# A change to a kernel

A Trainium2 kernel in raw Bass. Each change is traced through the code before it is run; then its result is given, and at the end why.

## The inputs

From the reference program:

~~~python
D_MODEL = 1024
BATCH = 1
SEQ = 256
DEPTH = 2
GRID_W = 64
CTX_LEN = 256
HEAD_DIM = 64
ATTN_WIDTH = D_MODEL // 2
N_Q_HEADS = ATTN_WIDTH // HEAD_DIM
N_KV_HEADS = 2
Q_GROUP = N_Q_HEADS // N_KV_HEADS
KV_WIDTH = N_KV_HEADS * HEAD_DIM
ATTN_SCALE = HEAD_DIM ** -0.5
Q_BLOCK = 128
ROPE_THETA = 10000.0
POOL_WINDOWS = (2, 4, 8, 16)
POOL_WIDTH = D_MODEL - ATTN_WIDTH
POOL_GROUP_DIM = POOL_WIDTH // len(POOL_WINDOWS)
IN_A_WIDTH = ATTN_WIDTH + 2 * KV_WIDTH + POOL_WIDTH
OUT_A_WIDTH = ATTN_WIDTH + POOL_WIDTH
CHUNK = 128
GMLP_WIDTH = D_MODEL
GMLP_GROUPS = 8
GMLP_GROUP_DIM = GMLP_WIDTH // GMLP_GROUPS
D_FF = 2816
N_MOD = 9
EPS = 1e-6
N_EVEN = (DEPTH + 1) // 2
N_ODD = DEPTH // 2
CHUNK_2 = 64
ROPE_BASE = 10000.0
RET_HEADS = 4
RET_DIM = 128
RET_VDIM = 128
ATT_HEADS = 8
ATT_DIM = 64
ATT_LEFT_CHUNKS = 8
REL_CLIP = 128
REL_SIZE = CHUNK_2 - 1 + REL_CLIP + 1
SB_HEADS = 16
SB_DIM = 64
SB_BLOCK = 128
N_EXPERTS = 16
N_GROUPS = 4
TOP_K = 2
D_EXPERT = 512
def setup_inputs(seed=0):
    out = dict(first_inputs(seed))
    for name, value in second_inputs(seed + 1).items():
        if name != "x":
            out[name + "_2"] = value
    return out
def setup_inputs(seed=0):
    import zlib
    import numpy as np
    out = dict(_drawn_inputs(seed))
    spreads = {}
    factors = {'qk_norm_g': 5.309,
     'norm1_g_2': 4.371,
     'att_q_norm_g_2': 5.34,
     'att_k_norm_g_2': 7.848,
     'att_rel_bias_2': 3.883}
    for name, (base, spread) in spreads.items():
        noise = np.random.default_rng([zlib.crc32(name.encode()), seed]).standard_normal(out[name].shape)
        drawn = base * np.exp(spread * noise) if base else spread * noise
        out[name] = __import__('jax').numpy.asarray(drawn.astype(out[name].dtype))
    for name, factor in factors.items():
        out[name] = (out[name] * factor).astype(out[name].dtype)
    return out
~~~

## The kernel

This version passes the check below. Parts that the changes do not touch are left out, as marked.

~~~python
from contextlib import ExitStack
import numpy as np
import concourse.bass as bass
from concourse import mybir
ALU = mybir.AluOpType
ACT = mybir.ActivationFunctionType
AX = mybir.AxisListType
F32 = mybir.dt.float32
F32R = mybir.dt.float32r
P = 128
D = 1024
KT = D // P
S = 256
# ... lines 14 to 18 left out
EPS = 1e-6
WINDOWS = (2, 4, 8, 16)
CH = 64
NE, NG, DE = 16, 4, 512
ET = DE // P
REL = 192
BIG = 1e30
# ... lines 26 to 31 stand in the diff
MOD_TILES = 30 * KT
N_FIRST, N_DUAL = 2, 3
ROW_TILE0 = (N_FIRST + N_DUAL) * KT
N_ROWS = 25
DOWN_ROWS = {0: (15, KT), 1: (15 + KT, 2)}
N_ROWS_C = 13
UNITS = (
    ("mod", N_FIRST * 4), ("up0", FT), ("down0", KT), ("a_in", 5), ("a_out", 4),
    ("up1", FT), ("down1", KT), ("up2", FT), ("down2", KT), ("c_in", 8), ("c_out", 4),
    ("up3", FT), ("down3", KT), ("e_in", 14), ("e_out", 4), ("moe0", NE * 6),
    ("o_in", 12), ("o_out", 4), ("moe1", NE * 6),
)
UNIT0 = {}
_u = 0
for _name, _n in UNITS:
    UNIT0[_name] = _u
# ... lines 48 to 56 left out
LIN0 = {"a_in": 0, "a_out": 5, "c_in": 9, "c_out": 17, "e_in": 21, "e_out": 35, "o_in": 39, "o_out": 51}
# ... lines 58 to 94 left out
FFNS = ((0, 0, 2), (2, 0, 8), (3, 72, 2), (5, 72, 8))
# ... lines 96 to 142 left out
    before = np.concatenate([strict, np.ones((P, P)), strict], 1)
    t["before"], t["after"] = before, (before - 1.0) * BIG
    return np.concatenate([np.asarray(t[k], np.float32).reshape(P, n) for k, n in _TABS], 1)
class Line:
    def __init__(self, eng, sem):
        self.eng, self.sem, self.n = eng, sem, 0
    def __call__(self, instruction):
        instruction.then_inc(self.sem, 1)
        self.n += 1
    def wait(self):
        self.eng.wait_ge(self.sem, self.n)
def repeat(eng, n, step, body, peel=0, tail=0):
# ... lines 155 to 167 left out
def wait(eng, sem, value):
    if not isinstance(value, int) or value > 0:
        eng.wait_ge(sem, value)
def row(ap, i):
    return ap[:, bass.ds(i, 1), :].rearrange("p a n -> p (a n)")
def program(nc, x_in, cols_in, tabs_in, pool_w_in, w_sp_in, b_sp_in, router_in, router_b_in, rel_in,
            mod_w, mod_dual, mod_rows, up_w, down_w, lin_w, moe_w, ext_dram, out):
    with ExitStack() as ctx:
        def sb(name, shape):
            return ctx.enter_context(nc.sbuf_tensor(name, shape, F32))
        def sem(name):
            return ctx.enter_context(nc.semaphore(name))
        def rounded(name, at, shape):
            return nc.alloc_sbuf_tensor_at(name, shape, F32R, offset=at)
# ... lines 182 to 187 stand in the diff
        h_parts = rounded("h_parts", H_at, [P, KT, 2 * S])
        H_LOW, H_HIGH = h_parts[:, :, 0:S], h_parts[:, :, S:2 * S]
        G_at = -(-nc.sbuf_base // 32) * 32
        G = sb("G", [P, FT, 2 * S])
        SG_at = -(-nc.sbuf_base // 32) * 32
        SG = sb("SG", [P, 4, BANK])
        CAT_at = -(-nc.sbuf_base // 32) * 32
# ... lines 195 to 213 left out
        rt, rs = roots[:, 0, :], roots[:, 1, :]
        cond_rows = sb("cond_rows", [P, N_ROWS, KT])
        over = ctx.enter_context(nc.sbuf_tensor("over", [1, 1], mybir.dt.int32))
        small = sb("small", [P, 64])
        eps = sb("eps", [P, 1])
        work = sb("work", [P, 24, 32])
# ... lines 220 to 225 stand in the diff
        act_line, dve_line = sem("act_line"), sem("dve_line")
        cond_ready, mods_ready = sem("cond_ready"), sem("mods_ready")
        rows_full = [sem(f"rows_full{k}") for k in range(4)]
        acc_steps, colsum_done, rows_taken = sem("acc_steps"), sem("colsum_done"), sem("rows_taken")
        sq_ready, ms_psum, rt_ready, xn_ready, h_ready = (
            sem(n) for n in ("sq_ready", "ms_psum", "rt_ready", "xn_ready", "h_ready"))
        silu_ready, g_ready, x_updated = sem("silu_ready"), sem("g_ready"), sem("x_updated")
        lin_ready = sem("lin_ready")
        hsq_ready, hms_psum, hrt_ready, hn_ready = (
            sem(n) for n in ("hsq_ready", "hms_psum", "hrt_ready", "hn_ready"))
        rot_psum, rot_ready = sem("rot_psum"), sem("rot_ready")
        pool_psum, pool_ready, poolw_psum = sem("pool_psum"), sem("pool_ready"), sem("poolw_psum")
        at_scores, at_max, at_exp, at_probs, at_tpsum, at_tready, at_out, at_kept = (
            sem(n) for n in ("at_scores", "at_max", "at_exp", "at_probs", "at_tpsum", "at_tready",
                             "at_out", "at_kept"))
        cat_ready = sem("cat_ready")
        v_sums, v_ready, sv_psum = sem("v_sums"), sem("v_ready"), sem("sv_psum")
        re_scores, re_decayed, re_out, re_kept = (
            sem(n) for n in ("re_scores", "re_decayed", "re_out", "re_kept"))
        sb_scores, sb_z, sb_zs, sb_log, sb_l, sb_lm, sb_sums, sb_w, sb_a, sb_out, sb_kept = (
            sem(n) for n in ("sb_scores", "sb_z", "sb_zs", "sb_log", "sb_l", "sb_lm", "sb_sums", "sb_w",
                             "sb_a", "sb_out", "sb_kept"))
        ro_psum, ro_scores, ro_masks, ro_ranks, ro_listed = (
            sem(n) for n in ("ro_psum", "ro_scores", "ro_masks", "ro_ranks", "ro_listed"))
        ht_psum, ht_ready, ht_low = sem("ht_psum"), sem("ht_ready"), sem("ht_low")
        w_high, w_low = sem("w_high"), sem("w_low")
        mo_sel, mo_gpsum, mo_ghigh, mo_gathered, mo_tpsum, mo_tready, mo_silu, mo_g = (
            sem(n) for n in ("mo_sel", "mo_gpsum", "mo_ghigh", "mo_gathered", "mo_tpsum", "mo_tready",
                             "mo_silu", "mo_g"))
        mo_gtpsum, mo_gthigh, mo_gtready, mo_yhigh, mo_y = (
            sem(n) for n in ("mo_gtpsum", "mo_gthigh", "mo_gtready", "mo_yhigh", "mo_y"))
        y_psum = sem("y_psum")
        rest = [{n: sem(f"rest{l}_{n}") for n in ("full0", "full1", "full2", "full3", "unit", "tpsum", "t",
                                                  "bpsum", "b", "silu", "weighted", "g")} for l in range(2)]
        dual_full = [sem(f"dual_full{k}") for k in range(2)]
        hr_ready, hb_psum = sem("hr_ready"), sem("hb_psum")
        dual_steps, dual_summed, scales_ready = sem("dual_steps"), sem("dual_summed"), sem("scales_ready")
        h_high, h_low = sem("h_high"), sem("h_low")
        stored, eps_ready = sem("stored"), sem("eps_ready")
        def tab(name):
            return tabs[:, TAB[name]]
        def col(name):
            return cols[:, COL[name]]
# ... lines 269 to 274 stand in the diff
        g_parts = rounded("g_parts", G_at, [P, FT, 2 * S])
        UP_HIGH = [g_parts[:, KT * i:KT * (i + 1), S:2 * S] for i in range(2)]
        IN_HIGH = [rounded(f"IN_HIGH{i}", G_at + (7168 + UW * i) * 4, [P, UW])[:, :] for i in range(2)]
        def by_tile(ap):
            return ap.rearrange("p (k c) -> p k c", k=KT)
        def scratch(at, *shape):
# ... lines 281 to 302 left out
        WIDE = GROUP * CAP
        HTH = rounded("HTH", CAT_at, [P, TT, D])
        HTL = (rounded("HTL0", CB_at + KT * WIDE * 4, [P, D]), rounded("HTL1", late_at + KT * WIDE * 4, [P, D]))
# ... lines 306 to 310 left out
        GXH, GXL = (rounded(name, G_at + (at + i * ET * CAP) * 4, [P, ET * CAP]) for i, name in enumerate(("GXH", "GXL")))
# ... lines 312 to 314 left out
        GATE, GT = sg_flat[:, 0:DE], sg_flat[:, DE:2 * DE]
# ... lines 316 to 319 left out
        def w_high_tiles(i):
            return (W_FLAT[i % 3][:, :].rearrange("p (k c) -> p k c", k=KT) if i % 3 < 2 else H_HIGH)
# ... lines 322 to 329 left out
            if not before.startswith("down"):
                return G[:, d, 0:N]
            return CAT[:, d, :] if N == S else SG[:, d, :] if d < 4 else cat_flat[:, (d - 4) * N:(d - 3) * N]
        def mean_squares(n):
            return PS[:, 0 if NORMS[n][5].startswith("moe") else 7, 0:NORMS[n][0]]
        block = ctx.enter_context(nc.Block())
# ... lines 336 to 341 stand in the diff
                return w[bass.ds(i, 1)].rearrange("a p n -> p (a n)")
            def stream(name, n, w, first, width=UW, peel=0):
                u0 = UNIT0[name]
                repeat(sp, n, SLOTS, lambda g, s, i: load(u0 + s, g, 1, i + (u0 + 1), width,
                                                          source(w, i + first)), peel)
            def up(f):
                lead, first = 2, UNIT0[f"up{f}"]
                for i in range(lead):
                    load(first + i, 0, 0, first + i + 1, UW, source(up_w, FT * f + i))
                for n, j0, rows, row0, dual in ups(f):
                    def body(g, s, i):
                        if not (isinstance(i, int) and j0 + i + lead >= FT):
                            load(first + lead + j0 + s, g, 0, i + (first + lead + j0 + 1), UW,
                                 source(up_w, i + (FT * f + j0 + lead)))
                        for k in dual_chunks(dual, s):
                            q = g * KT + k
                            wait(sp, dual_steps, q * 2 - 2)
                            sp.dma_start(DUAL_W[:, k % 2, :], source(mod_dual, q)).then_inc(dual_full[k % 2], 16)
                        for r, k in chunks(rows, s):
                            q = g * (KT * rows) + (KT * (row0 + r) + k)
                            wait(sp, acc_steps, q - 3)
                            sp.dma_start(ROWS_W[:, k % 4, :], source(mod_rows, q)).then_inc(rows_full[k % 4], 16)
                    repeat(sp, n, 4, body, peel=1 if f == 0 else 0)
            def down(f):
                u0, lead = UNIT0[f"down{f}"], 2
                r0, n_rows = DOWN_ROWS.get(f, (0, 0))
                if not n_rows:
                    stream(f"down{f}", KT, down_w, KT * f, FT * P)
                    return
                for i in range(lead):
                    load(u0 + i, 0, 0, u0 + i + 1, FT * P, source(down_w, KT * f + i))
                for i in range(KT):
                    if i + lead < KT:
                        load(u0 + i + lead, 0, 0, u0 + i + lead + 1, FT * P, source(down_w, KT * f + i + lead))
                    for k in range(KT if i < n_rows else 0):
# ... lines 377 to 382 stand in the diff
                sp.wait_ge(ro_listed, l + 1)
                with sp.If(sp.value_load(over[0:1, 0:1], min_val=0, max_val=1) > 0):
                    sp.wait_ge(unit_done, u0 + NE * 6)
                    def body(g, s, i):
                        wait(sp, sems["unit"], i - 3)
                        sp.dma_start(ring[:, s, 0:UW], source(moe_w, i + NE * 6 * l)).then_inc(sems[f"full{s}"], 16)
                    repeat(sp, NE * 6, SLOTS, body, peel=1)
                    sp.wait_ge(sems["unit"], NE * 6)
            stream("mod", N_FIRST * 4, mod_w, 0, peel=1)
            up(0)
            down(0)
            stream("a_in", 5, lin_w, LIN0["a_in"])
            stream("a_out", 4, lin_w, LIN0["a_out"])
            up(1)
            down(1)
            up(2)
            down(2)
            stream("c_in", 8, lin_w, LIN0["c_in"])
            stream("c_out", 4, lin_w, LIN0["c_out"])
            up(3)
# ... lines 403 to 413 stand in the diff
            sp.wait_ge(stored, 16)
        @block.tensor
# ... lines 416 to 422 stand in the diff
                    for k in range(KT):
                        last = mm(PS[:, 6, 2 * (ct + c):2 * (ct + c) + 2], w[:, k, c * P:(c + 1) * P],
                                  cond[:, k, 0:2], start=(k == 0), stop=(k == KT - 1))
                last.then_inc(unit_done, 1)
            def first_mods():
                u0 = UNIT0["mod"]
                pe.wait_ge(cond_ready, 1)
                for i in range(N_FIRST * 4):
# ... lines 431 to 433 left out
                    arrived(u0 + i)
                    mod_unit(u0 + i, 2 * i)
# ... lines 436 to 453 left out
            def norm(n):
                N = NORMS[n][0]
# ... lines 456 to 459 left out
            def up(f):
                N = NORMS[FFNS[f][0]][0]
# ... lines 462 to 464 left out
                for n, j0, rows, row0, dual in ups(f):
                    def body(g, s, i):
# ... lines 467 to 469 left out
                        else:
                            pe.wait_ge(w_low, i + (SPLIT0[f"up{f}"] + j0 + 1))
                        wait(pe, g_ready, i + (FT * f + j0 - depth + 1))
                        w = slot(u)
                        for h in range(2):
                            dst = PS[:, 2 * (s % 2) + h, :] if N > S else PS[:, s % 4, h * S:(h + 1) * S]
                            for k in range(KT):
                                if isinstance(i, int) and i + j0 == 0 and h == 0:
                                    (h_arrived if N > S else h_split)(FFNS[f][0], k)
                                if N == S:
                                    high = UP_HIGH[s % 2][:, k, h * P:(h + 1) * P]
                                    low = by_tile(ring_low[:, u % SLOTS, 0:UW])[:, k, h * P:(h + 1) * P]
# ... lines 482 to 486 left out
                        last.then_inc(unit_done, 1)
# ... lines 488 to 495 left out
            def down(f):
                N = NORMS[FFNS[f][0]][0]
                sides, u0 = N // S, UNIT0[f"down{f}"]
# ... lines 499 to 501 left out
                def body(g, s, i):
# ... lines 503 to 507 left out
                    last.then_inc(unit_done, 1)
# ... lines 509 to 511 left out
            def in_products(name, i, s, dst, weights_move, at, first):
                slot_i = (UNIT0[name] + i) % SLOTS
                if name in SPLIT0:
                    high, low = by_tile(IN_HIGH[s % 2]), by_tile(ring_low[:, slot_i, 0:UW])
# ... lines 516 to 525 left out
            def in_arrived(name, unit, g, s, i):
                if name in SPLIT0:
                    pe.wait_ge(w_low, i + (SPLIT0[name] + unit + 1))
# ... lines 529 to 551 left out
            def out_proj(name):
                u0 = UNIT0[name]
# ... lines 554 to 623 left out
            def mixer_a():
                u0 = UNIT0["a_in"]
# ... lines 626 to 694 left out
            def mixer_o():
                by_features("o_in", 8, 0, 0, 8)
                by_tokens("o_in", 4, 8, 8)
                pe.wait_ge(lin_ready, LIN_TILE0["o_in"] + 12)
# ... lines 699 to 730 left out
            def moe(l):
                u0, v0, e0 = UNIT0[f"moe{l}"], SPLIT0[f"moe{l}"], NE * l
# ... lines 733 to 754 left out
                def gather(g, d, bank):
                    for t in range(TT):
                        low = HTL[t][:, d * P:(d + 1) * P]
                        for i, h in enumerate((HTH[:, t, d * P:(d + 1) * P], low)):
                            last = mm(PS[:, bank, 0:WIDE], h, LIST[g % 2][:, t, :], start=(t + i == 0), stop=(t + i == TT))
                    last.then_inc(mo_gpsum, 1)
                def turn_list(e):
                    words = LIST_WORDS[e // GROUP % 2][:, :, e % GROUP * CAP:(e % GROUP + 1) * CAP]
                    for t in range(TT):
                        tr(PS[0:CAP, 3, t * P:(t + 1) * P], words[:, t, :], tab("ident"))
                    for t in range(TT):
                        last = mm(PS[0:CAP, 3, S:S + 1], words[:, t, :], work[:, 22, t * NE + e:t * NE + e + 1],
                                  start=(t == 0), stop=(t == TT - 1))
                    last.then_inc(mo_tpsum, 1)
                def scatter(e):
                    pe.wait_ge(mo_y, 2 * (e0 + e) + 2)
                    pe.wait_ge(mo_tready, e0 + e + 1)
                    for d in range(KT):
                        for i, y in enumerate((YGH, YGL)):
                            mm(PS[:, 4 + d // 2, (d % 2) * S:(d % 2 + 1) * S], y[0:CAP, d * P:(d + 1) * P],
                               LIST_T[0:CAP, e % 2, :], start=(e == 0 and d % 2 == 0 and i == 0),
                               stop=(e == NE - 1 and d % 2 == 1 and i == 1), skip_group_check=True)
                pe.wait_ge(mo_sel, 4 * l + 1)
                for d in range(KT):
                    if d >= 3:
# ... lines 780 to 835 stand in the diff
                                for i, (x, w) in enumerate(((GXH, high), (GXH, low), (GXL, high))):
                                    last = mm(PS[0:CAP, n, :].rearrange("p (a c) -> p a c", a=2), x[:, part_g],
# ... lines 838 to 843 stand in the diff
            def rest_pass(l):
                sems = rest[l]
                with pe.If(pe.value_load(over[0:1, 0:1], min_val=0, max_val=1) > 0):
                    comb = work[:, 17, :].rearrange("p (t e) -> p t e", t=TT)
                    for t in range(TT):
                        last = tr(PS[0:NE, 1, t * P:(t + 1) * P], comb[:, t, :], tab("ident"))
# ... lines 850 to 860 left out
                    def body(g, s, e):
                        for f in range(ET):
                            u = 6 * s + f
                            pe.wait_ge(sems[f"full{u % SLOTS}"], g * 48 + 16 * (u // SLOTS + 1))
# ... lines 865 to 870 left out
                            last.then_inc(sems["unit"], 1)
                        for h in range(2):
                            u = 6 * s + 4 + h
                            pe.wait_ge(sems[f"full{u % SLOTS}"], g * 48 + 16 * (u // SLOTS + 1))
# ... lines 875 to 881 left out
                            last.then_inc(sems["unit"], 1)
# ... lines 883 to 911 left out
        def _(act):
            line = Line(act, act_line)
            af = act.activation
# ... lines 915 to 917 left out
            def norm(n):
                N, base, shift, _, _, before = NORMS[n]
                load_table(SQRT)
                for d in range(KT):
                    wait(act, x_updated, UPDATES[before] - (KT - 1 - d) * (N // S) if n else 0)
                    af(squares(n, d), X[:, d, 0:N], ACT.Square).then_inc(sq_ready, 1)
# ... lines 924 to 926 left out
                af(rt[:, 0:N], mean_squares(n), ACT.Sqrt, bias=eps[:, 0:1]).then_inc(rt_ready, 1)
                if n == 0:
                    act.wait_ge(scales_ready, 2)
                def high(d):
                    act.wait_ge(h_ready, H_TILE0[n] + d + 1)
                    af(H_HIGH[:, d, :], H[:, d, 0:S], ACT.Copy).then_inc(h_high, 1)
                for d in range(KT):
                    act.wait_ge(xn_ready, KT * n + d + 1)
                    for j in range(N // S):
                        h = H[:, d, j * S:(j + 1) * S]
                        af(h, h, ACT.Identity, scale=NA[:, n, j, d:d + 1],
                           bias=mod_col(base, shift, d, j)).then_inc(h_ready, 1)
                    if n in H_SPLIT0 and d:
                        high(d - 1)
                if n in H_SPLIT0:
# ... lines 942 to 948 stand in the diff
                u = UNIT0[f"up{f}"] + s
                act.wait_ge(full[u % SLOTS], g * 16 + 16 * (u // SLOTS + 1))
                act.wait_ge(unit_done, i + (UNIT0[f"up{f}"] - 1))
                af(UP_HIGH[s % 2], by_tile(ring[:, u % SLOTS, 0:UW]), ACT.Copy).then_inc(w_high, 1)
            def up(f):
                N = NORMS[FFNS[f][0]][0]
                for n, j0, _, _, _ in ups(f):
                    def body(g, s, i):
                        if f and not (isinstance(i, int) and i + j0 + 1 >= FT):
                            split(f, g, s + j0 + 1, i + (j0 + 1))
                        act.wait_ge(unit_done, i + (UNIT0[f"up{f}"] + j0 + 1))
                        wait(act, g_ready, i + (FT * f + j0 - 3))
                        src = PS[:, 2 * (s % 2), :] if N > S else PS[:, s % 4, 0:S]
                        af(SG[:, s % 4, 0:N], src, ACT.Silu).then_inc(silu_ready, 1)
                    repeat(act, n, 4, body, peel=(1 if f == 0 else 0))
            def evacuate(name, tile, unit, dst, func=ACT.Copy):
                if name in SPLIT0 and unit + 1 < dict(UNITS)[name]:
                    split_in(name, unit + 1)
                act.wait_ge(unit_done, UNIT0[name] + unit + 1)
# ... lines 968 to 970 left out
                af(dst, src, func).then_inc(lin_ready, 1)
            def head_norm(which, src, sq):
                number, n, bank, _ = HEAD_NORMS[which]
                load_table(SQRT)
                for c in range(n):
                    w = slice(c * BANK, (c + 1) * BANK)
                    af(sq[:, w], src[:, w], ACT.Square).then_inc(hsq_ready, 1)
                act.wait_ge(hms_psum, number)
                af(work[:, 0, 0:8 * n], PS[:, bank, 0:8 * n], ACT.Sqrt, bias=eps[:, 0:1]).then_inc(hrt_ready, 1)
            def attention(which):
# ... lines 981 to 983 left out
                for s in range(19):
# ... lines 985 to 992 left out
                    if 2 <= s <= 17:
# ... lines 994 to 997 left out
                        af(PT[:, it % 2, 0:W], PS[:, 4 + it % 2, 0:W], ACT.Copy).then_inc(at_tready, 1)
                    if s >= 3 and (s - 3) % 4 == 3:
                        i = (s - 3) // 4
                        act.wait_ge(at_out, first + 4 * i + 4)
                        af(CAT[:, cat0 + i, :], PS[:, 6 + i % 2, 0:S], ACT.Copy).then_inc(at_kept, 1)
            def mixer_a():
# ... lines 1004 to 1011 left out
                for c in range(2):
                    af(A_POOLED[:, 2 * c:2 * c + 2, :], PS[:, 4 + c, :].rearrange("p (g n) -> p g n", g=2),
                       ACT.Copy).then_inc(pool_ready, 1)
                act.wait_ge(cat_ready, 1)
                attention("a")
            def mixer_c():
# ... lines 1018 to 1025 left out
                af(small[:, 18:20], small[:, 16:18], ACT.Sqrt, scale=1.0 / D, bias=eps[:, 0:1]).then_inc(v_sums, 1)
            def mixer_e():
# ... lines 1028 to 1037 left out
                for c in range(2):
                    act.wait_ge(re_out, 2 * c + 2)
                    af(E_T[:, c * BANK:(c + 1) * BANK], PS[:, 4 + c, :], ACT.Copy).then_inc(re_kept, 1)
# ... lines 1041 to 1044 left out
            def mixer_o():
# ... lines 1046 to 1050 left out
                for s in range(19):
                    if s < 16:
# ... lines 1053 to 1060 left out
                        af(e, e, ACT.Ln, bias=1.0).then_inc(sb_log, 1)
                    if 2 <= s <= 17:
# ... lines 1063 to 1065 left out
                        af(a, a, ACT.Exp).then_inc(sb_a, 1)
                    if s >= 3 and s % 2 == 0:
                        tile = (s - 3) // 2
                        act.wait_ge(sb_out, 2 * tile + 2)
                        af(CAT[:, tile, :], PS[:, 4 + tile % 2, 0:S], ACT.Copy).then_inc(sb_kept, 1)
            def moe(l):
                u0, e0 = UNIT0[f"moe{l}"], NE * l
                act.wait_ge(ro_psum, l + 1)
                af(work[:, 0, :], PS[:, 0, 0:TT * NE], ACT.Sigmoid).then_inc(ro_scores, 1)
                for c in range(4):
# ... lines 1076 to 1086 stand in the diff
                def listed(e):
                    act.wait_ge(mo_tpsum, e0 + e + 1)
                    af(LIST_T[0:CAP, e % 2, :], PS[0:CAP, 3, 0:S], ACT.Copy)
# ... lines 1090 to 1127 stand in the diff
                sems = rest[l]
                with act.If(act.value_load(over[0:1, 0:1], min_val=0, max_val=1) > 0):
                    act.wait_ge(sems["tpsum"], 1)
                    af(combT, PS[0:NE, 1, 0:S], ACT.Copy).then_inc(sems["t"], 1)
                    for c in range(8):
                        act.wait_ge(sems["bpsum"], c + 1)
                        af(CB[:, 2 * c:2 * c + 2, :], PS[:, c % 4, :].rearrange("p (e n) -> p e n", e=2), ACT.Copy)\
                            .then_inc(sems["b"], 1)
                    def body(g, s, e):
                        for f in range(ET):
                            act.wait_ge(sems["unit"], e * 6 + (f + 1))
                            wait(act, sems["weighted"], e * 4 + (f - 3))
                            af(SG[:, f, 0:S], PS[:, f, 0:S], ACT.Silu).then_inc(sems["silu"], 1)
# ... lines 1141 to 1148 left out
            af(cond[:, :, :].rearrange("p k c -> p (k c)"), col("c"), ACT.Silu).then_inc(cond_ready, 1)
# ... lines 1150 to 1152 left out
            af(cond_rows[:, N_ROWS_C:, :], c_cols[:, :, 2].unsqueeze(1).to_broadcast([P, N_ROWS - N_ROWS_C, KT]),
               ACT.Silu).then_inc(cond_ready, 1)
# ... lines 1155 to 1179 left out
        def _(pool):
# ... lines 1181 to 1187 left out
            for h in range(16):
# ... lines 1189 to 1192 left out
                pool.tensor_tensor(zs, z, tab("after"), ALU.add).then_inc(sb_zs, 1)
                pool.wait_ge(sb_l, h + 1)
                pool.tensor_tensor(lm, lm, tab("before"), ALU.mult).then_inc(sb_lm, 1)
        @block.vector
        def _(dve):
# ... lines 1198 to 1200 left out
            def take_mods(run, sem, value):
                a, b = MOD_RUNS[run]
                dve.wait_ge(sem, value)
# ... lines 1204 to 1220 left out
            def norm(n):
                N = NORMS[n][0]
# ... lines 1223 to 1229 left out
                for d in range(KT):
                    tt(H[:, d, 0:N], X[:, d, 0:N], rs[:, 0:N], ALU.mult).then_inc(xn_ready, 1)
# ... lines 1232 to 1240 left out
            def split(f, s, i):
                u = UNIT0[f"up{f}"] + s
                dve.wait_ge(w_high, i + (SPLIT0[f"up{f}"] + 1))
                tt(by_tile(ring_low[:, u % SLOTS, 0:UW]), by_tile(ring[:, u % SLOTS, 0:UW]), UP_HIGH[s % 2],
                   ALU.subtract).then_inc(w_low, 1)
            def up(f):
                N = NORMS[FFNS[f][0]][0]
# ... lines 1248 to 1294 left out
            def down(f):
                N = NORMS[FFNS[f][0]][0]
                _, base, gate = FFNS[f]
                u0 = UNIT0[f"down{f}"]
# ... lines 1299 to 1385 left out
            def mixer_c():
# ... lines 1387 to 1400 left out
                dve.tensor_tensor(CAT[:, :, :], C_T[:, :, :], C_U[:, :, :], ALU.mult).then_inc(cat_ready, 1)
# ... lines 1402 to 1421 left out
            def mixer_o():
                split_in("o_in", range(1, 12))
                for s in range(18):
                    if s < 16:
# ... lines 1426 to 1429 left out
                        ts(z, PS[:, s % 2, 0:384], 0.125, None, ALU.mult).then_inc(sb_z, 1)
                    if s >= 2:
# ... lines 1432 to 1435 left out
                        tt(o_work("a", h), o_work("zs", h), PS[:, 2 + h % 2, 0:384], ALU.subtract).then_inc(sb_w, 1)
# ... lines 1437 to 1442 left out
            def route(l):
# ... lines 1444 to 1479 left out
                for c in range(4):
                    n = slice((c % 2) * BANK, (c % 2 + 1) * BANK)
                    dve.wait_ge(ht_ready, 4 * l + c + 1)
                    tt(HTL[c // 2][:, n], PS[:, 4 + c, :], HTH[:, c // 2, n], ALU.subtract).then_inc(ht_low, 1)
# ... lines 1484 to 1492 left out
                line(ts(over[:, :], w2(20)[0:1, 0:1], CAP + 0.5, None, ALU.is_gt))
                step(ts(w(17), w(23), CAP - 0.5, None, ALU.is_gt))
                tt(w(17), w(17), w(22), ALU.mult).then_inc(ro_listed, 1)
            def moe(l):
                u0, v0, e0 = UNIT0[f"moe{l}"], SPLIT0[f"moe{l}"], NE * l
                route(l)
                dve.wait_ge(ro_listed, l + 1)
                def lists(g):
                    if g >= 2:
                        dve.wait_ge(mo_tpsum, e0 + GROUP * (g - 1))
                    for t in range(TT):
                        at = t * NE + GROUP * g
                        last = tt(LIST[g % 2][:, t, :].rearrange("p (e n) -> p e n", e=GROUP),
# ... lines 1506 to 1515 stand in the diff
                    w = slice(d * WIDE, (d + 1) * WIDE)
                    tt(HXL[g % 2][:, w], PS[:, bank, 0:WIDE], HXH[g % 2][:, w], ALU.subtract).then_inc(mo_gathered, 1)
                def outputs(e):
                    for n in range(2):
                        dve.wait_ge(mo_yhigh, 2 * (e0 + e) + n + 1)
# ... lines 1521 to 1556 stand in the diff
                for d in range(KT):
                    stt(out=X[:, d, 0:S], in0=PS[:, 4 + d // 2, (d % 2) * S:(d % 2 + 1) * S],
                        scalar=mod_col(144 + 48 * l, 5, d, 0), in1=X[:, d, 0:S], op0=ALU.mult, op1=ALU.add)\
                        .then_inc(x_updated, 1)
            def rest_pass(l):
                sems = rest[l]
                with dve.If(dve.value_load(over[0:1, 0:1], min_val=0, max_val=1) > 0):
                    def body(g, s, e):
                        for f in range(ET):
                            dve.wait_ge(sems["silu"], e * 4 + (f + 1))
                            tt(SG[:, f, S:2 * S], SG[:, f, 0:S], row(CB, e), ALU.mult).then_inc(sems["weighted"], 1)
                            dve.wait_ge(sems["weighted"], e * 4 + (f + 1))
                            wait(dve, sems["unit"], e * 6 - 6)
# ... lines 1570 to 1613 left out
    both = np.stack([gate, up], 1).reshape(KT, P, 2, m // P, P)
# ... lines 1615 to 1617 left out
def kernel(**inputs):
# ... lines 1619 to 1648 left out
    moe = np.empty((2, NE, 6, P, UW), np.float32)
# ... lines 1650 to 1670 left out
~~~

## The check

Each version is built for the chip and then run in the instruction-level simulator with its race detector on. The run must end, and the outputs must be finite and agree with the reference within bounds. A version can fail by a data race, a semaphore race, a deadlock, NaN or inf, wrong values, a read of memory that it has not written, or a refusal by the build. The simulator fills memory that was never written with NaN and refuses most reads of bytes that still belong to an earlier tile. The race detector takes semaphore waits and drains, with what follows from them, as order. Queue order serves between TensorE's matmuls and transposes, except in the row-tile case below; on another engine it does not order a compute instruction's write after an earlier compute instruction's read, whatever the distance. It also counts as data races, when nothing orders them, two engines on one PSUM bank and 32-partition quadrant, reads included; two matmuls from different row tiles of one tiling mode into one bank and quadrant; and two Pool instructions in which different Q7 cores both read or both write the same 16 partitions, the cores being counted from each operand's start partition. A wait on an engine's compute instruction covers its earlier compute instructions. Most reads of SBUF or PSUM bytes last written under another tensor's name are refused, padding included.

## Change 1, to the kernel above

~~~diff
--- before.py
+++ after.py
@@ -26,6 +26,12 @@
 UW = KT * 2 * P
 CAP = 96
 GROUP = 4
+MOE_SLOTS = 5
+MOE_ORDER = [(0, i) for i in range(4)]
+for _e in range(1, NE):
+    MOE_ORDER += [(_e, 0), (_e, 1), (_e - 1, 4), (_e - 1, 5), (_e, 2), (_e, 3)]
+MOE_ORDER += [(NE - 1, 4), (NE - 1, 5)]
+MOE_AT = {unit: _p for _p, unit in enumerate(MOE_ORDER)}
 SLOTS = 4
 BANK = 512
 SQRT, EXP_LN = 3, 6
@@ -182,6 +188,8 @@
         ring_at = -(-nc.sbuf_base // 32) * 32
         ring = sb("ring", [P, SLOTS, FT * P])
         ring_low = rounded("ring_low", ring_at, [P, SLOTS, FT * P])
+        moe_ring = nc.alloc_sbuf_tensor_at("moe_ring", [P, MOE_SLOTS, UW], F32, offset=ring_at)
+        moe_low = rounded("moe_low", ring_at, [P, MOE_SLOTS, UW])
         X = sb("X", [P, KT, 2 * S])
         H_at = -(-nc.sbuf_base // 32) * 32
         H = sb("H", [P, KT, 2 * S])
@@ -220,6 +228,7 @@
         combT = rs[0:NE, 0:S]
         PS = ctx.enter_context(nc.psum_tensor("PS", [P, 8, BANK], F32))
         full = [sem(f"weights_full{s}") for s in range(SLOTS)]
+        moe_full = [sem(f"moe_full{s}") for s in range(MOE_SLOTS)]
         unit_done = sem("unit_done")
         ld_first, ld_rest, ld_ext = sem("ld_first"), sem("ld_rest"), sem("ld_ext")
         ext_ready, ext_stored = sem("ext_ready"), sem("ext_stored")
@@ -269,6 +278,14 @@
         def mod_col(base, m, d, j):
             at = base + m * KT + d
             return M[:, at, j:j + 1]
+        def landed(u):
+            return 16 * ((u - (6 * NE if u >= UNIT0["o_in"] else 0)) // SLOTS + 1)
+        def moe_slot(l, p):
+            return (p + 4) % MOE_SLOTS
+        def moe_landed(l, p):
+            return 16 * (p // MOE_SLOTS + 1 + l * (20 if moe_slot(l, p) == 4 else 19))
+        MOE_TAKES = (1, 2, 3, 3, 0)
+        O_IN_TAKES = (91, 93, 94, 95)
         def slot(u, k=KT):
             return ring[:, u % SLOTS, 0:UW].rearrange("p (k c) -> p k c", k=k)
         g_flat = G[:, :, :].rearrange("p a b -> p (a b)")
@@ -336,6 +353,8 @@
         @block.sync
         def _(sp):
             def load(u, g, turns, count, width, src):
+                if u >= UNIT0["o_in"] and u < UNIT0["o_in"] + SLOTS:
+                    count = UNIT0["moe0"] + SLOTS + 1 + O_IN_TAKES[u % SLOTS]
                 wait(sp, unit_done, count - SLOTS)
                 sp.dma_start(ring[:, u % SLOTS, 0:width], src).then_inc(full[u % SLOTS], 16)
             def source(w, i):
@@ -377,6 +396,13 @@
                         q = (r0 + i) * KT + k
                         sp.wait_ge(acc_steps, q - 3)
                         sp.dma_start(ROWS_W[:, k % 4, :], source(mod_rows, q)).then_inc(rows_full[k % 4], 16)
+            def moe(l):
+                u0 = UNIT0[f"moe{l}"]
+                for p, (e, i) in enumerate(MOE_ORDER):
+                    free = u0 + p - MOE_SLOTS + 1 if p >= MOE_SLOTS else u0 - SLOTS + MOE_TAKES[moe_slot(l, p)] + 1
+                    sp.wait_ge(unit_done, free)
+                    sp.dma_start(moe_ring[:, moe_slot(l, p), :], moe_w[6 * (NE * l + e) + i])\
+                        .then_inc(moe_full[moe_slot(l, p)], 16)
             def rest_pass(l):
                 sems = rest[l]
                 u0 = UNIT0[f"moe{l}"]
@@ -403,11 +429,11 @@
             down(3)
             stream("e_in", 14, lin_w, LIN0["e_in"])
             stream("e_out", 4, lin_w, LIN0["e_out"])
-            stream("moe0", NE * 6, moe_w, 0)
+            moe(0)
             rest_pass(0)
-            stream("o_in", 12, lin_w, LIN0["o_in"])
+            stream("o_in", 12, lin_w, LIN0["o_in"], peel=1)
             stream("o_out", 4, lin_w, LIN0["o_out"])
-            stream("moe1", NE * 6, moe_w, NE * 6)
+            moe(1)
             rest_pass(1)
             sp.wait_ge(x_updated, UPDATES["moe1"])
             sp.dma_start(out, X[:, :, 0:S]).then_inc(stored, 16)
@@ -416,7 +442,7 @@
         def _(pe):
             mm, tr = pe.matmul, pe.transpose
             def arrived(u, g=0, turns=0):
-                pe.wait_ge(full[u % SLOTS], g * (16 * turns) + 16 * (u // SLOTS + 1))
+                pe.wait_ge(full[u % SLOTS], g * (16 * turns) + landed(u))
             def mod_unit(u, ct):
                 w = slot(u)
                 for c in range(2):
@@ -780,56 +806,37 @@
                         pe.wait_ge(mo_gathered, 32 * l + d - 2)
                     gather(0, d, d % 3)
                 turn_list(0)
-                for e in range(NE):
+                def unit(e, i):
+                    p = MOE_AT[e, i]
+                    pe.wait_ge(w_low, v0 + p + 1)
+                    return w_high_tiles(p), by_tile(moe_low[:, moe_slot(l, p), :])
+                def gate_up(e, f):
                     group, part = e // GROUP, e % GROUP
-                    more = group + 1 < NE // GROUP
-                    if part == 0:
-                        pe.wait_ge(mo_gathered, 32 * l + KT * (group + 1))
-                    cols_x = [slice(k * WIDE + part * CAP, k * WIDE + (part + 1) * CAP) for k in range(KT)]
                     XH, XL = HXH[group % 2], HXL[group % 2]
+                    high, low = unit(e, f)
+                    if 4 * (e0 + e) + f >= 2:
+                        pe.wait_ge(mo_g, 4 * (e0 + e) + f - 1)
+                    for k in range(KT):
+                        x = slice(k * WIDE + part * CAP, k * WIDE + (part + 1) * CAP)
+                        for i, (a, w) in enumerate(((XH, high), (XH, low), (XL, high))):
+                            last = mm(PS[0:CAP, 2, (f % 2) * S:(f % 2 + 1) * S], a[:, x], w[:, k, :],
+                                      start=(k + i == 0), stop=(k + i == KT + 1))
+                    last.then_inc(unit_done, 1)
+                def turn_products(e):
+                    pe.wait_ge(mo_g, 4 * (e0 + e) + 4)
+                    pe.wait_ge(mo_tready, e0 + e + 1)
                     for f in range(ET):
-                        u = u0 + 6 * e + f
-                        pe.wait_ge(w_low, v0 + 6 * e + f + 1)
-                        if f == 1:
-                            pe.wait_ge(mo_tready, e0 + e + 1)
-                        if 4 * (e0 + e) + f >= 2:
-                            pe.wait_ge(mo_g, 4 * (e0 + e) + f - 1)
-                        high, low = w_high_tiles(f), by_tile(ring_low[:, u % SLOTS, 0:UW])
-                        for k in range(KT):
-                            for i, (x, w) in enumerate(((XH, high), (XH, low), (XL, high))):
-                                last = mm(PS[0:CAP, 2 + f % 2, 0:2 * P], x[:, cols_x[k]], w[:, k, :],
-                                          start=(k + i == 0), stop=(k + i == KT + 1))
-                        last.then_inc(unit_done, 1)
-                        if f == 1 and e:
-                            scatter(e - 1)
-                    if more:
-                        if part == 0:
-                            pe.wait_ge(mo_sel, 4 * l + group + 2)
-                        if e:
-                            pe.wait_ge(mo_y, 2 * (e0 + e) - 1)
-                        gather(group + 1, 2 * part, 0)
-                    pe.wait_ge(mo_g, 4 * (e0 + e) + 4)
-                    for f in range(ET):
-                        last = tr(PS[:, 2, f * CAP:(f + 1) * CAP], GT[0:CAP, f * P:(f + 1) * P],
+                        last = tr(PS[:, 3, f * CAP:(f + 1) * CAP], GT[0:CAP, f * P:(f + 1) * P],
                                   tab("ident")[0:CAP, 0:CAP])
                     last.then_inc(mo_gtpsum, 1)
-                    if more:
-                        if e:
-                            pe.wait_ge(mo_y, 2 * (e0 + e))
-                        gather(group + 1, 2 * part + 1, 1)
-                    if e + 1 < NE:
-                        turn_list(e + 1)
+                def down_products(e):
+                    group, part = e // GROUP, e % GROUP
+                    if group + 1 < NE // GROUP:
+                        pe.wait_ge(mo_gathered, 32 * l + KT * (group + 1) + 2 * part + 2)
                     pe.wait_ge(mo_gtready, e0 + e + 1)
                     for h in range(2):
-                        u = u0 + 6 * e + 4 + h
-                        pe.wait_ge(w_low, v0 + 6 * e + h + 5)
-                        high, low = w_high_tiles(4 + h), by_tile(ring_low[:, u % SLOTS, 0:UW])
+                        high, low = unit(e, 4 + h)
                         for n in range(2):
-                            if h == 0:
-                                if more:
-                                    pe.wait_ge(mo_gathered, 32 * l + KT * (group + 1) + 2 * part + n + 1)
-                                elif e:
-                                    pe.wait_ge(mo_y, 2 * (e0 + e) + n - 1)
                             for f in range(2):
                                 part_g = slice((2 * h + f) * CAP, (2 * h + f + 1) * CAP)
                                 cut = slice(4 * f + 2 * n, 4 * f + 2 * n + 2)
@@ -838,6 +845,31 @@
                                               w[:, cut, :], start=(h + f + i == 0),
                                               stop=(h + f + i == 4), skip_group_check=True)
                         last.then_inc(unit_done, 1)
+                pe.wait_ge(mo_gathered, 32 * l + KT)
+                for e in range(NE):
+                    group, part = e // GROUP, e % GROUP
+                    if part == 0:
+                        pe.wait_ge(mo_gathered, 32 * l + KT * (group + 1))
+                    gate_up(e, 0)
+                    if e:
+                        turn_products(e - 1)
+                    gate_up(e, 1)
+                    if e:
+                        down_products(e - 1)
+                    gate_up(e, 2)
+                    if e:
+                        pe.wait_ge(mo_gtready, e0 + e)
+                        turn_list(e)
+                    gate_up(e, 3)
+                    if e:
+                        scatter(e - 1)
+                    if group + 1 < NE // GROUP:
+                        if part == 0:
+                            pe.wait_ge(mo_sel, 4 * l + group + 2)
+                        gather(group + 1, 2 * part, 0)
+                        gather(group + 1, 2 * part + 1, 1)
+                turn_products(NE - 1)
+                down_products(NE - 1)
                 scatter(NE - 1)
                 rest_pass(l)
                 mm(PS[:, 0, 0:2], tab("zeros"), tabs[:, 0:2], start=True, stop=True).then_inc(y_psum, 1)
@@ -942,7 +974,7 @@
                     high(KT - 1)
             def split_in(name, i):
                 u = UNIT0[name] + i
-                act.wait_ge(full[u % SLOTS], 16 * (u // SLOTS + 1))
+                act.wait_ge(full[u % SLOTS], landed(u))
                 act.wait_ge(unit_done, max(UNIT0[name], u - 1))
                 af(IN_HIGH[i % 2], ring[:, u % SLOTS, 0:UW], ACT.Copy).then_inc(w_high, 1)
             def split(f, g, s, i):
@@ -1076,11 +1108,12 @@
                     act.wait_ge(ht_psum, 4 * l + c + 1)
                     af(HTH[:, c // 2, (c % 2) * BANK:(c % 2 + 1) * BANK], PS[:, 4 + c, :], ACT.Copy)\
                         .then_inc(ht_ready, 1)
-                def split(e, i):
-                    u = u0 + 6 * e + i
-                    act.wait_ge(full[u % SLOTS], 16 * (u // SLOTS + 1))
-                    act.wait_ge(unit_done, u - 2)
-                    af(w_high_tiles(i), by_tile(ring[:, u % SLOTS, 0:UW]), ACT.Copy).then_inc(w_high, 1)
+                def split(p):
+                    if p >= 6 * NE:
+                        return
+                    act.wait_ge(moe_full[moe_slot(l, p)], moe_landed(l, p))
+                    act.wait_ge(unit_done, u0 + p - 2 if p >= 3 else u0)
+                    af(w_high_tiles(p), by_tile(moe_ring[:, moe_slot(l, p), :]), ACT.Copy).then_inc(w_high, 1)
                 def gathered(g, d, bank):
                     act.wait_ge(mo_gpsum, 32 * l + KT * g + d + 1)
                     af(HXH[g % 2][:, d * WIDE:(d + 1) * WIDE], PS[:, bank, 0:WIDE], ACT.Copy).then_inc(mo_ghigh, 1)
@@ -1090,38 +1123,47 @@
                     af(PLACE_W[0:CAP, e % 2:e % 2 + 1], PS[0:CAP, 3, S:S + 1], ACT.Copy).then_inc(mo_tready, 1)
                 def outputs(e):
                     act.wait_ge(mo_tready, e0 + e + 1)
-                    act.wait_ge(unit_done, u0 + 6 * e + 6)
+                    act.wait_ge(unit_done, u0 + MOE_AT[e, 5] + 1)
                     for n in range(2):
                         af(YGH[0:CAP, n * BANK:(n + 1) * BANK], PS[0:CAP, n, :], ACT.Copy,
                            scale=PLACE_W[0:CAP, e % 2:e % 2 + 1]).then_inc(mo_yhigh, 1)
-                split(0, 0)
-                split(0, 1)
+                def gate(e, f):
+                    act.wait_ge(unit_done, u0 + MOE_AT[e, f] + 1)
+                    if 4 * (e0 + e) + f >= 4:
+                        act.wait_ge(mo_g, 4 * (e0 + e) + f - 3)
+                    af(GATE[0:CAP, f * P:(f + 1) * P], PS[0:CAP, 2, (f % 2) * S:(f % 2) * S + P], ACT.Silu)\
+                        .then_inc(mo_silu, 1)
+                def turned(e):
+                    act.wait_ge(mo_gtpsum, e0 + e + 1)
+                    af(GXH[:, :], PS[:, 3, 0:ET * CAP], ACT.Copy).then_inc(mo_gthigh, 1)
+                split(0)
+                split(1)
+                split(2)
                 for d in range(KT):
                     gathered(0, d, d % 3)
                 listed(0)
                 for e in range(NE):
                     group, part = e // GROUP, e % GROUP
-                    more = group + 1 < NE // GROUP
+                    gate(e, 0)
                     if e:
+                        turned(e - 1)
+                    split(MOE_AT[e, 0] + 3)
+                    gate(e, 1)
+                    split(MOE_AT[e, 1] + 3)
+                    if e:
+                        split(MOE_AT[e - 1, 4] + 3)
                         outputs(e - 1)
-                    for f in range(ET):
-                        if f < 3:
-                            split(e, f + 2)
-                        act.wait_ge(unit_done, u0 + 6 * e + f + 1)
-                        if 4 * (e0 + e) + f >= 4:
-                            act.wait_ge(mo_g, 4 * (e0 + e) + f - 3)
-                        af(GATE[0:CAP, f * P:(f + 1) * P], PS[0:CAP, 2 + f % 2, 0:P], ACT.Silu).then_inc(mo_silu, 1)
-                    split(e, 5)
-                    if more:
+                        split(MOE_AT[e - 1, 5] + 3)
+                    gate(e, 2)
+                    if e:
+                        listed(e)
+                    split(MOE_AT[e, 2] + 3)
+                    gate(e, 3)
+                    split(MOE_AT[e, 3] + 3)
+                    if group + 1 < NE // GROUP:
                         gathered(group + 1, 2 * part, 0)
-                    act.wait_ge(mo_gtpsum, e0 + e + 1)
-                    af(GXH[:, :], PS[:, 2, 0:ET * CAP], ACT.Copy).then_inc(mo_gthigh, 1)
-                    if more:
                         gathered(group + 1, 2 * part + 1, 1)
-                    if e + 1 < NE:
-                        listed(e + 1)
-                        split(e + 1, 0)
-                        split(e + 1, 1)
+                turned(NE - 1)
                 outputs(NE - 1)
                 rest_pass(l)
             def rest_pass(l):
@@ -1506,10 +1548,11 @@
                                   tab("iota").unsqueeze(1).to_broadcast([P, GROUP, CAP]),
                                   work[:, 23, at:at + GROUP].unsqueeze(2).to_broadcast([P, GROUP, CAP]), ALU.is_equal)
                     last.then_inc(mo_sel, 1)
-                def split(e, i):
-                    u = u0 + 6 * e + i
-                    dve.wait_ge(w_high, v0 + 6 * e + i + 1)
-                    tt(by_tile(ring_low[:, u % SLOTS, 0:UW]), by_tile(ring[:, u % SLOTS, 0:UW]), w_high_tiles(i),
+                def split(p):
+                    if p >= 6 * NE:
+                        return
+                    dve.wait_ge(w_high, v0 + p + 1)
+                    tt(by_tile(moe_low[:, moe_slot(l, p), :]), by_tile(moe_ring[:, moe_slot(l, p), :]), w_high_tiles(p),
                        ALU.subtract).then_inc(w_low, 1)
                 def gathered(g, d, bank):
                     dve.wait_ge(mo_ghigh, 32 * l + KT * g + d + 1)
@@ -1521,36 +1564,44 @@
                         w = slice(n * BANK, (n + 1) * BANK)
                         stt(out=YGL[0:CAP, w], in0=PS[0:CAP, n, :], scalar=PLACE_W[0:CAP, e % 2:e % 2 + 1],
                             in1=YGH[0:CAP, w], op0=ALU.mult, op1=ALU.subtract).then_inc(mo_y, 1)
+                def gated(e, f):
+                    dve.wait_ge(mo_silu, 4 * (e0 + e) + f + 1)
+                    w = slice(f * P, (f + 1) * P)
+                    if f == 0 and e0 + e:
+                        dve.wait_ge(mo_gtpsum, e0 + e)
+                    tt(GT[0:CAP, w], GATE[0:CAP, w], PS[0:CAP, 2, (f % 2) * S + P:(f % 2) * S + 2 * P], ALU.mult)\
+                        .then_inc(mo_g, 1)
+                def turned(e):
+                    dve.wait_ge(mo_gthigh, e0 + e + 1)
+                    tt(GXL[:, :], PS[:, 3, 0:ET * CAP], GXH[:, :], ALU.subtract).then_inc(mo_gtready, 1)
                 lists(0)
-                split(0, 0)
-                split(0, 1)
+                split(0)
+                split(1)
                 for d in range(KT):
                     gathered(0, d, d % 3)
+                split(2)
                 for e in range(NE):
                     group, part = e // GROUP, e % GROUP
-                    more = group + 1 < NE // GROUP
+                    gated(e, 0)
                     if e:
+                        turned(e - 1)
+                    split(MOE_AT[e, 0] + 3)
+                    gated(e, 1)
+                    split(MOE_AT[e, 1] + 3)
+                    if e:
+                        split(MOE_AT[e - 1, 4] + 3)
                         outputs(e - 1)
-                    for f in range(ET):
-                        if f < 3:
-                            split(e, f + 2)
-                        dve.wait_ge(mo_silu, 4 * (e0 + e) + f + 1)
-                        w = slice(f * P, (f + 1) * P)
-                        if f == 0 and e0 + e:
-                            dve.wait_ge(mo_gtpsum, e0 + e)
-                        tt(GT[0:CAP, w], GATE[0:CAP, w], PS[0:CAP, 2 + f % 2, P:2 * P], ALU.mult).then_inc(mo_g, 1)
-                        if f == 1 and more and part == 0:
-                            lists(group + 1)
-                    split(e, 5)
-                    if more:
+                        split(MOE_AT[e - 1, 5] + 3)
+                    if part == 0 and group + 1 < NE // GROUP:
+                        lists(group + 1)
+                    gated(e, 2)
+                    split(MOE_AT[e, 2] + 3)
+                    gated(e, 3)
+                    split(MOE_AT[e, 3] + 3)
+                    if group + 1 < NE // GROUP:
                         gathered(group + 1, 2 * part, 0)
-                    dve.wait_ge(mo_gthigh, e0 + e + 1)
-                    tt(GXL[:, :], PS[:, 2, 0:ET * CAP], GXH[:, :], ALU.subtract).then_inc(mo_gtready, 1)
-                    if more:
                         gathered(group + 1, 2 * part + 1, 1)
-                    if e + 1 < NE:
-                        split(e + 1, 0)
-                        split(e + 1, 1)
+                turned(NE - 1)
                 outputs(NE - 1)
                 rest_pass(l)
                 dve.wait_ge(y_psum, l + 1)
~~~

### Trace

1. Hunks in order.
- Constants: `MOE_SLOTS`, `MOE_ORDER`, `MOE_AT`.
- `moe_ring` and `moe_low` are laid over `ring` at `ring_at`; there are five new semaphores `moe_full`.
- Helpers: `landed`, `moe_slot`, `moe_landed`, `MOE_TAKES`, `O_IN_TAKES`.
- SP: `load` overrides `count` for four o_in unit numbers. A new `moe(l)` loads in `MOE_ORDER`, and o_in gets `peel=1`.
- PE: `arrived` uses `landed`. The expert loop is rewritten: gate and up products go to two halves of bank 2, turned products to bank 3 columns 0:384, and down products of e-1 sit inside expert e.
- ACT: `split_in` uses `landed`; `split(p)`, `gate` and `turned` follow the new order.
- DVE: `split(p)`, `gated` and `turned` follow the same order.

2. Sizes. FT = 22, so `ring` holds 4 x 2816 = 11264 floats per partition. `moe_ring` needs 5 x 2048 = 10240, which fits, and no SBUF is added. The DMA writes `moe_ring` whole before ACT and DVE read it under that name. DVE writes `moe_low` before PE reads it. Naming closes.

3. Unit numbers. Summing `UNITS` gives e_out 163, moe0 167, o_in 263, o_out 275, moe1 279. `MOE_ORDER` has 4 + 15*6 + 2 = 96 entries. PE runs (e,0), (e,1), (e-1,4), (e-1,5), (e,2), (e,3), which is that order, with one `unit_done` increment per unit.

4. Are the first five moe loads early? p = 0 goes to moe slot 4, floats 8192..10240, over ring slot 3 (8448..10496), last used by unit 163. `MOE_TAKES[4]` = 0 gives a wait of 167-4+0+1 = 164, so unit 163 is done. p = 1 is moe slot 0 (unit 164) and waits 165. p = 2 is slot 1 (unit 165) and waits 166. p = 3 and 4 reach ring slot 2 (unit 166) and wait 167. For p >= 5 the wait is u0+p-4, so unit p-5 in the same slot is done. All covered.

5. Semaphore counts. Slot 4 takes p = 0, 5, ..., 95, 20 loads; the others take 19. `moe_landed` adds exactly these for l = 1. `landed(263)` = 16*(167//4+1) = 672. Slot 3 had 41 loads through unit 163, so the 42nd is this one. Counts agree.

6. PSUM bank 2. PE writes `PS[0:CAP, 2, (f % 2) * S:(f % 2 + 1) * S]`, so f = 0 is columns 0:256 and f = 1 is columns 256:512. Both are in one 2 KiB bank, over partitions 0..95, quadrants 0 to 2. The removed code used `PS[0:CAP, 2 + f % 2, 0:2 * P]`, two different banks. Can PE write one half while ACT or DVE reads the other?

7. Run e = 0, l = 0. `gate_up(0, 0)` ends with `unit_done` = 168. No turn or down products come between, since e is 0. `gate_up(0, 1)` waits `w_low >= v0 + 2`. The condition `4 * (e0 + e) + f >= 2` is 1 >= 2, false, so there is no `mo_g` wait. `w_low` position 1 comes from DVE `split(1)`, issued before the gather steps and before any `gated`. PE therefore starts 24 matmuls into bank 2 at once.

8. ACT meanwhile runs `gate(0, 0)`. It waits `unit_done >= u0 + 1`, then reads `PS[0:CAP, 2, 0:128]`. That wait is met at exactly the moment PE moves to unit (0,1). DVE `gated(0, 0)` then reads `PS[0:CAP, 2, 128:256]` after `mo_silu`. Nothing orders either read against PE's writes to columns 256:512. The Trainium skill's PSUM page states that two engines on one bank and quadrant at once collide even at disjoint columns, and that the guard must be by bank and quadrant, not by address.

9. Does a middle trip order them? At e = 5, f = 1, l = 0, PE waits `mo_g >= 4*5 + 1 - 1 = 20`, which covers products through (4,3) only. The read of (5,0) raises `mo_g` to 21. `turn_products(4)` lies between with `mo_g >= 20` and `mo_tready >= 5`, which also do not cover it. The wait protects the half being overwritten, not the bank. For f = 3 the wait is 22, while the read of (5,2) gives 23. The exposure recurs at each of these places.

10. ACT against DVE in the same bank. ACT `gate(0, 1)` waits `unit_done >= u0 + 2` and no `mo_g`, since 1 is below 4. DVE `gated(0, 0)` may still be reading bank 2. Two readers also count, so this is another unordered pair.

11. Bank 3. `turn_products(e)` waits `mo_tready`, covering ACT's earlier list reads. `turn_list(e)` follows `mo_gtready >= e0 + e`, after DVE's read of the turned values. ACT `turned` precedes DVE's through `mo_gthigh`. This bank closes.

12. The o_in loads. Units 263..266 wait 263, 259, 261 and 262, matching last positions 95, 91, 93 and 94. What of turns 1 and 2? `stream` calls `load(u0 + s, ...)`, and `rest_pass` indexes `ring[:, s, 0:UW]` and `full{s}` with `peel=1`, so s stays 0..3 in the loop. If those later turns also pass s in 0..3, u is again 263..266 and the override replaces the real count, so a slot can be reloaded before its use. `repeat` itself is left out, but the printed callers point that way. This comes later than bank 2.

13. Ranking. Bank 2 in the first expert of moe0 is met first, and it holds on any schedule because no wait exists between the accesses. The o_in override would be a second unordered access. The forecast is a data race, as a PSUM bank conflict between PE writes and ACT or DVE reads.

Verdict before the run: it fails with a data race (chance of passing: 3 in 100).

### Result

The version failed with a data race.

~~~text
PsumBankConflict: PSUM bank conflict (core 0): Activation READ(PS) and the earlier PE WRITE(PS) both use PSUM bank 2, partitions 0-31, and nothing orders them: the earlier instruction is PE instruction #6496 and engine Activation is only synchronized with PE instructions through #6476.
Prior Instruction I-7083 :  PE Matmult out=[dt.float32@PS_set+1280:[[4096, 96], [1, 256]]] in=[dt.float32r@moe_low_51_set+1536:[[10240, 128], [1, 256]], dt.float32r@HXH0_59_set+2304:[[3072, 128], [1, 96]]] start_tensor_calc=False stop_tensor_calc=False tile_size=(128, 128) tile_position=(0, 0) 
Current Instruction I-15435 : ACT Activation wait:S[unit_done]>=168 out=[dt.float32@SG_set:[[2048, 96], [1, 128]]] in=[dt.float32@PS_set+1024:[[4096, 96], [1, 128]], 0, 1, 0] func=ActivationFunctionType.Silu  update:S[mo_silu]++1
~~~

## Trying a fix

Steps 7 and 8 found it: `unit_done`>=168 releases `gate(0, 0)` on bank 2 while PE, seen only through #6476, runs #6496 for unit (0,1). Every `gate_up` must await the preceding `gated`. Step 12's likely reuse of the o_in override is confined to turn 0.

~~~diff
--- before.py
+++ after.py
@@ -354,5 +354,5 @@
         def _(sp):
             def load(u, g, turns, count, width, src):
-                if u >= UNIT0["o_in"] and u < UNIT0["o_in"] + SLOTS:
+                if isinstance(count, int) and UNIT0["o_in"] < count <= UNIT0["o_in"] + SLOTS:
                     count = UNIT0["moe0"] + SLOTS + 1 + O_IN_TAKES[u % SLOTS]
                 wait(sp, unit_done, count - SLOTS)
@@ -815,6 +815,6 @@
                     XH, XL = HXH[group % 2], HXL[group % 2]
                     high, low = unit(e, f)
-                    if 4 * (e0 + e) + f >= 2:
-                        pe.wait_ge(mo_g, 4 * (e0 + e) + f - 1)
+                    if 4 * (e0 + e) + f >= 1:
+                        pe.wait_ge(mo_g, 4 * (e0 + e) + f)
                     for k in range(KT):
                         x = slice(k * WIDE + part * CAP, k * WIDE + (part + 1) * CAP)
~~~

With `mo_g` at 4 * (e0 + e) + f, both readers of the previous product finish before PE rewrites bank 2; the next `gate` follows through `unit_done`, which also parts ACT from DVE. No cycle appears: `gated(e, 0)` needs `turn_products(e - 1)`, issued before `gate_up(e, 1)`. Counts 264 to 267 identify the first four o_in loads; later ones keep their own waits. The left-out `repeat` and the untested later moe order are the remaining risks. Chance of passing: 82 in 100.

The patched version passed the check.

The run confirms that the patched program is free of the reported conflict in the simulator; it was not run on a chip. The patch cures the fault, giving up PE's next `gate_up` during reads of the preceding product. "must await" holds only while both halves share a bank. The o_in override, a guess at the left-out `repeat`, was never tested alone.

## Why change 1 failed

The rule that decides is the one for PSUM in the check, also on the Trainium skill's PSUM page: two engines may not meet in one bank and quadrant, disjoint columns included. Before the change `2 + f % 2` gave neighbouring units different banks, and `mo_g` guarded reuse two units later. The skill page measures error 1004 and wrong data for such overlaps, so results on a chip would likely be wrong too (not run).

The trace in hindsight. Steps 6 to 8 decided it, and the message names exactly that pair. Recounted: units 163, 167, 263, 279; `landed(263)` = 672; o_in waits 263, 259, 261, 262; step 9's values 20, 21, 22, 23.

Step 10's ACT/DVE pair follows from the code but was not reported. Step 12 rested on the left-out `repeat`, and the failing run stopped at bank 2 before it could show. The patched version applies the override only where `count` is an integer from 264 to 267, so later turns keep their real count. The doubt was likely right, but no run shows it alone.

To carry over. When a change moves alternating matmul outputs from two PSUM banks into halves of one, check that some chain of waits orders every two accesses by different engines to that bank and quadrant, whatever their columns. A wait that guards reuse two units later does not by itself order the neighbouring unit's reads.
